# A change to a kernel

A Trainium2 kernel in raw Bass. Each change is traced through the code before it is run; then its result is given, and at the end why.

## The inputs

From the reference program:

~~~python
D_MODEL = 1024
BATCH = 1
SEQ = 2048
DEPTH = 2
M_HEADS = 4
M_DHV = D_MODEL // M_HEADS
M_DHQK = M_DHV // 2
M_QK = M_HEADS * M_DHQK
M_V = M_HEADS * M_DHV
M_PROJ = 2 * M_QK + 2 * M_V + 2 * M_HEADS
CHUNK = 64
CONV_W = 3
N_MLSTM_LAYERS = (DEPTH + 1) // 2
N_CONV_LAYERS = DEPTH // 2
N_EXPERTS = 16
N_GROUPS = 4
EXPERTS_PER_GROUP = N_EXPERTS // N_GROUPS
TOP_K = 2
D_EXPERT = D_MODEL // 2
EPS = 1e-6
kernel_name = "hybrid_mlstm_shortconv_grouped_moe_adaln"
_drawn_inputs = setup_inputs
def setup_inputs(seed: int = 0) -> dict:
    key = jax.random.key(seed)
    ks = jax.random.split(key, 24)
    D = D_MODEL
    f32 = jnp.float32
    nrm = lambda k, shape, s: jax.random.normal(k, shape, f32) * s
    b_gates = jnp.concatenate([
        nrm(ks[7], (N_MLSTM_LAYERS, M_HEADS), 0.1),
        3.0 + nrm(ks[8], (N_MLSTM_LAYERS, M_HEADS), 0.5)], axis=-1)
    return {
        "x": nrm(ks[0], (BATCH, SEQ, D), 1.0),
        "c": nrm(ks[1], (BATCH, D), 1.0),
        "norm1_g": 1.0 + nrm(ks[2], (DEPTH, D), 0.02),
        "norm2_g": 1.0 + nrm(ks[3], (DEPTH, D), 0.02),
        "w_ada": nrm(ks[4], (DEPTH, D, 6 * D), 0.5 * D ** -0.5),
        "b_ada": nrm(ks[5], (DEPTH, 6 * D), 0.02),
        "m_w_in": nrm(ks[6], (N_MLSTM_LAYERS, D, M_PROJ), D ** -0.5),
        "m_b_gates": b_gates,
        "m_norm_g": 1.0 + nrm(ks[9], (N_MLSTM_LAYERS, M_V), 0.02),
        "m_w_out": nrm(ks[10], (N_MLSTM_LAYERS, M_V, D), M_V ** -0.5),
        "c_w_in": nrm(ks[11], (N_CONV_LAYERS, D, 3 * D), D ** -0.5),
        "c_conv_w": nrm(ks[12], (N_CONV_LAYERS, CONV_W, D), CONV_W ** -0.5),
        "c_conv_b": nrm(ks[13], (N_CONV_LAYERS, D), 0.02),
        "c_w_out": nrm(ks[14], (N_CONV_LAYERS, D, D), D ** -0.5),
        "w_router": nrm(ks[15], (D, N_EXPERTS), D ** -0.5),
        "b_router": nrm(ks[16], (N_EXPERTS,), 0.01),
        "e_w_gate": nrm(ks[17], (DEPTH, N_EXPERTS, D, D_EXPERT), D ** -0.5),
        "e_w_up": nrm(ks[18], (DEPTH, N_EXPERTS, D, D_EXPERT), D ** -0.5),
        "e_w_down": nrm(ks[19], (DEPTH, N_EXPERTS, D_EXPERT, D), D_EXPERT ** -0.5),
        "final_g": 1.0 + nrm(ks[20], (D,), 0.02),
    }
def setup_inputs(seed=0):
    import zlib
    import numpy as np
    out = dict(_drawn_inputs(seed))
    spreads = {}
    factors = {'m_norm_g': 3.358, 'c_conv_b': 4.148, 'final_g': 2.956}
    for name, (base, spread) in spreads.items():
        noise = np.random.default_rng([zlib.crc32(name.encode()), seed]).standard_normal(out[name].shape)
        drawn = base * np.exp(spread * noise) if base else spread * noise
        out[name] = __import__('jax').numpy.asarray(drawn.astype(out[name].dtype))
    for name, factor in factors.items():
        out[name] = (out[name] * factor).astype(out[name].dtype)
    return out
~~~

## The kernel

This version passes the check below. Parts that the changes do not touch are left out, as marked.

~~~python
import concourse.bass as bass
from concourse import mybir
from contextlib import ExitStack
F32 = mybir.dt.float32
F32R = mybir.dt.float32r
I32 = mybir.dt.int32
ACT = mybir.ActivationFunctionType
ALU = mybir.AluOpType
AX = mybir.AxisListType
P = 128
D = 1024
T = 2048
KT = D // P
NT = T // P
HALF = 512
NBLK = T // HALF
HEADS = 4
DQK = 128
DV = 256
NCOL = 3 * D
# ... lines 21 to 24 left out
DE = 512
FT = DE // P
MAX_TILES = 48
# ... lines 28 to 33 stand in the diff
    def __enter__(self):
        self.stack.__enter__()
        return self
# ... lines 37 to 40 left out
    def sb(self, name, shape, dt=F32):
        return self.stack.enter_context(self.nc.sbuf_tensor(f"{self.name}_{name}", shape, dt))
    def ps(self, name, shape):
        return self.stack.enter_context(self.nc.psum_tensor(f"{self.name}_{name}", shape, F32))
    def sem(self, name):
        self.sems.append(self.nc.alloc_semaphore(f"{self.name}_{name}"))
        return self.sems[-1]
# ... lines 48 to 53 left out
def stand(eng, passed):
    eng.sem_inc(passed, 1)
# ... lines 56 to 63 left out
def skewed(eng, step, head=2, behind=2, ahead=1):
# ... lines 65 to 67 left out
    with eng.Fori(head, NT // RING - ahead) as i:
# ... lines 69 to 71 left out
        for s in range(RING):
            step(i, s)
def cols(ap):
# ... lines 75 to 116 stand in the diff
                pool.memset(ident[:, :], 0.0).then_inc(id0, 1)
                pool.wait_ge(id0, 1)
                pool.affine_select(out=ident[:, :], in_=ident[:, :], compare_op=ALU.not_equal, fill=1.0,
                                   base=0, pattern=[[-1, P]], channel_multiplier=1).then_inc(id0, 1)
                pool.wait_ge(id0, 2)
            @block.scalar
# ... lines 123 to 175 stand in the diff
        w_raw = ph.sb("w_raw", [P, RING, KT, P])
        w_hi = ph.sb("w_hi", [P, RING, KT, P], F32R)
        w_lo = ph.sb("w_lo", [P, RING, KT, P], F32R)
        work = ph.sb("work", [P, (11 if combine else 9) * D])
        junk = ph.sb("junk", [P, D])
        view = lambda at, n: work[:, at * D:(at + n) * D]
        xin = view(0, 2).rearrange("p (s d) -> p s d", s=RING)
        row_a = view(2, 2).rearrange("p (s d) -> p s d", s=RING)
        row_b = view(4, 2).rearrange("p (s d) -> p s d", s=RING)
        u = view(9, 2).rearrange("p (s d) -> p s d", s=RING) if combine else row_a
        ng_b = view(10, 1) if combine else view(3, 1)
        scale_b, shift_b, gate_b = view(6, 1), view(7, 1), view(8, 1)
        stage = view(0, 4).rearrange("p (s t) -> p s t", s=RING)
        gate_rows = view(4, 2)
        c_rows = view(4, 2)
# ... lines 191 to 196 left out
        psum_t = ph.ps("psum_t", [P, RING, D])
        psum_o = ph.ps("psum_o", [P, NBLK, HALF])
        mod_in = ph.sem("mod_in")
# ... lines 200 to 204 left out
        passed = ph.sem("passed")
        um_ready = ph.sem("um_ready")
        u_ready = ph.sem("u_ready")
# ... lines 208 to 213 left out
        w_lo_ready = ph.sem("w_lo_ready")
# ... lines 215 to 217 left out
        if combine:
            ys, pos, pair_w, gate_row = combine
# ... lines 220 to 228 left out
        if blank is not None:
            zero = ph.sb("zero", [P, D])
            zero_ready = ph.sem("zero_ready")
            blank_out = ph.sem("blank_out")
        if gates:
            b_gates, gates_t = gates
            gw_raw = ph.sb("gw_raw", [P, KT, 8])
            gw_hi = ph.sb("gw_hi", [P, KT, 8], F32R)
            gw_lo = ph.sb("gw_lo", [P, KT, 8], F32R)
            gbias = ph.sb("gbias", [8, 1])
            gw_in = ph.sem("gw_in")
# ... lines 240 to 245 stand in the diff
            tap = ph.sb("tap", [P, RING, 4])
            taps_in = ph.sem("taps_in")
            tap_ready = ph.sem("tap_ready")
# ... lines 249 to 251 left out
        m_scale, m_shift = 1, 0
        CH = 6 if conv else 2
        if conv:
            kind_at = (D, 2 * D, 0)
            chunk_col = lambda i, q: kind_at[q % 3] + P * (q // 3) + i * (2 * P)
# ... lines 257 to 262 stand in the diff
            def _(sp):
                def load_x(n, s):
                    sp.dma_start(xin[:, s, :], x_src[bass.ds(n * P, P), :]).then_inc(x_in[s], 16)
                def load_w(col, s):
# ... lines 267 to 275 stand in the diff
                if gates:
                    with nc.allow_non_contiguous_dma(reason="eight gate columns"):
                        sp.dma_start(gw_raw[:, :, :], w_in[:, NCOL:NCOL + 8].rearrange("(k p) n -> p k n", p=P)).then_inc(gw_in, 16)
                        sp.dma_start(gbias[0:8, 0:1], b_gates[0, :].rearrange("(n a) -> n a", a=1)).then_inc(gw_in, 16)
                if conv:
# ... lines 281 to 284 left out
                for s in range(RING):
                    load_w(chunk_col(0, s), s)
                def step(i, s):
                    if combine:
                        if live(i, s):
                            sp.wait_ge(x2_ready, upto(i, s))
                            sp.dma_start(x_dst[bass.ds((i * RING + s) * P, P), :], xin[:, s, :]).then_inc(x_out[s], 16)
                        if live(i, s, 1) and live(i, s, -1):
                            sp.wait_ge(x_out[slot(s, -1)], 16 * uses(i, s, -1))
                            sp.wait_ge(um_ready, upto(i, s, -1))
                            load_x(i * RING + (s + 1), slot(s, 1))
                    elif live(i, s, RING):
                        sp.wait_ge(um_ready, upto(i, s))
                        load_x(i * RING + (s + RING), s)
                skewed(sp, step, behind=0)
                def store(i, q):
                    if conv:
                        if q % 3 == 2:
                            j, s = q // 3, (q // 3) % RING
                            sp.wait_ge(y_ready, i * (2 * NBLK) + NBLK * (j + 2))
                            sp.dma_start(out_t[bass.ds(i * (2 * P) + j * P, P), :], stage[:, s, :]).then_inc(out_done[s], 16)
# ... lines 306 to 321 stand in the diff
                    sp.wait_ge(gates_out, 16)
                n_out = (KT if conv else NCHUNK) // RING
                for s in range(RING):
                    sp.wait_ge(out_done[s], 16 * (n_out + 1))
            @block.gpsimd
            def _(pool):
                pool.memset(mhalf[:, :], -0.5).then_inc(const_ready, 1)
                pool.wait_ge(const_ready, 1)
                def gather(n, s, count):
                    pool.tensor_copy(idx[:, s, :], pos[:, :, bass.ds(n, 1)].rearrange("p j a -> p (j a)")).then_inc(idx_ready, 1)
                    pool.wait_ge(idx_ready, count)
                    stand(pool, passed)
                    for j, dst in enumerate((row_a, row_b)):
                        pool.indirect_dma_start(dst[:, s, :], None, ys, bass.IndirectOffsetOnAxis(ap=idx[:, s, j:j + 1], axis=0)).then_inc(rows_in[s], 16)
                def step(i, s):
                    if combine and live(i, s, RING):
                        pool.wait_ge(x2_ready, upto(i, s))
                        gather(i * RING + (s + RING), s, upto(i, s, RING))
                    if live(i, s):
                        pool.wait_ge(ssq_ready, upto(i, s, 1))
                        stand(pool, passed)
# ... lines 343 to 345 left out
                    if live(i, s, UM):
                        pool.wait_ge(um_ready, upto(i, s, UM))
                        pool.tensor_tensor(u[:, slot(s, UM), :], u[:, slot(s, UM), :], shift_b, ALU.add).then_inc(u_ready, 1)
                if combine:
                    gather(0, 0, 1)
                    gather(1, 1, 2)
                pool.wait_ge(mod_ready, 1)
# ... lines 353 to 368 stand in the diff
                    act.wait_ge(wr_in[s], loaded)
                    if blocks is not None:
                        act.wait_ge(blk_done, blocks)
# ... lines 372 to 376 left out
                def step(i, s):
                    if live(i, s):
                        if combine:
# ... lines 380 to 384 left out
                    if live(i, s, HI):
                        act.wait_ge(tr_done, upto(i, s, HI))
                        act.activation(u_hi[:, :, bass.ds((i * RING + (s + HI)) * P, P)],
                                       psum_t[:, slot(s, HI), :].rearrange("p (k t) -> p k t", k=KT), ACT.Copy).then_inc(hi_done, 1)
                    if combine and live(i, s, 1):
                        weigh(i, s, 1)
                if combine:
# ... lines 392 to 394 left out
                if gates:
# ... lines 396 to 398 left out
                if combine:
                    for s in range(RING):
                        act.wait_ge(x_out[s], 16 * (NT // RING))
                def body(i, q, more):
                    if conv:
                        if q % 3 == 0:
                            j = q // 3
                            for b in range(NBLK):
                                act.wait_ge(y_ready, i * (2 * NBLK) + NBLK * j + b + 1)
                                act.wait_ge(blk_done, i * (CH * NBLK) + NBLK * q + b + 1)
                                act.activation(c_rows[:, b * HALF:(b + 1) * HALF], psum_o[:, b, :], ACT.Copy).then_inc(ev_act, 1)
                    else:
                        act.wait_ge(out_done[q % RING], 16 * i + 16)
                        for b in range(NBLK):
                            act.wait_ge(blk_done, i * (CH * NBLK) + NBLK * q + b + 1)
# ... lines 414 to 424 stand in the diff
                        act.activation(gate_rows[0:8, b * HALF:(b + 1) * HALF], psum_o[0:8, b, :], ACT.Identity, bias=gbias[0:8, 0:1]).then_inc(gates_ev, 1)
            @block.vector
            def _(dve):
                dve.sem_inc(lo_done, RING)
                dve.wait_ge(mod_in, 48)
                dve.scalar_tensor_tensor(out=scale_b, in0=scale_b, scalar=1.0, in1=ng_b,
                                         op0=ALU.add, op1=ALU.mult).then_inc(mod_ready, 1)
                dve.wait_ge(mod_ready, 1)
                if conv:
                    dve.sem_inc(y_ready, NBLK)
                def weights(i, s, n):
                    dve.tensor_copy(wts[:, slot(s, n), :], pair_w[:, :, bass.ds(i * RING + (s + n), 1)].rearrange("p j a -> p (j a)")).then_inc(wts_ready, 1)
                def split_w(n1, s):
                    dve.wait_ge(w_hi_ready, n1)
                    dve.tensor_tensor(w_lo[:, s, :, :], w_raw[:, s, :, :], w_hi[:, s, :, :].bitcast(F32), ALU.subtract).then_inc(w_lo_ready, 1)
                def low(i, s):
                    if live(i, s, LO):
                        dve.wait_ge(hi_done, upto(i, s, LO + RING))
                        dst = bass.ds((i * RING + (s + LO)) * P, P)
                        dve.tensor_tensor(u_lo[:, :, dst], psum_t[:, slot(s, LO), :].rearrange("p (k t) -> p k t", k=KT),
                                          u_hi[:, :, dst].bitcast(F32), ALU.subtract).then_inc(lo_done, 1)
                def step(i, s):
                    if combine and live(i, s):
# ... lines 448 to 453 left out
                    if combine:
                        low(i, s)
                    if combine and live(i, s):
# ... lines 457 to 461 left out
                    if live(i, s, UM):
                        n = slot(s, UM)
                        dve.wait_ge(rstd_ready, upto(i, s, UM))
                        if combine:
# ... lines 466 to 468 left out
                        dve.scalar_tensor_tensor(out=u[:, n, :], in0=xin[:, n, :], scalar=rstd[:, n:n + 1], in1=scale_b,
                                                 op0=ALU.mult, op1=ALU.mult).then_inc(um_ready, 1)
                    if not combine:
                        low(i, s)
                if combine:
# ... lines 474 to 477 left out
                if gates:
# ... lines 479 to 481 left out
                if conv:
# ... lines 483 to 486 left out
                def body(i, q, more):
                    if conv:
                        j, kind = q // 3, q % 3
                        n0 = i * (2 * NBLK) + NBLK * j
                        if kind == 0:
                            dve.tensor_copy(tap[:, j, :], taps[:, bass.ds(i * 2 + j, 1), :].rearrange("p a j -> p (a j)")).then_inc(tap_ready, 1)
                        if kind == 1:
                            for b in range(NBLK):
                                cs, at = c_rows[:, b * HALF:(b + 1) * HALF], b * HALF
                                dve.wait_ge(ev_act, n0 + (NBLK + b + 1))
                                dve.wait_ge(blk_done, i * (CH * NBLK) + NBLK * q + b + 1)
                                dve.tensor_tensor(z_rows[:, 2 + at:2 + at + HALF], cs, psum_o[:, b, :], ALU.mult).then_inc(z_ready, 1)
                            for b in range(NBLK):
                                cs, at = c_rows[:, b * HALF:(b + 1) * HALF], b * HALF
                                if b == 0:
                                    dve.wait_ge(tap_ready, i * 2 + (j + 1))
                                    dve.wait_ge(z_ready, n0 + (NBLK + 1))
                                dve.tensor_scalar(cs, z_rows[:, 2 + at:2 + at + HALF], tap[:, j, 2:3], tap[:, j, 3:4],
                                                  ALU.mult, ALU.add).then_inc(zc_ready, 1)
                                for m, o in ((1, 1), (0, 0)):
                                    dve.wait_ge(zc_ready, i * (2 * NBLK * 3) + 3 * (NBLK * j + b) + 2 - m)
                                    dve.scalar_tensor_tensor(out=cs, in0=z_rows[:, o + at:o + at + HALF], scalar=tap[:, j, m:m + 1],
                                                             in1=cs, op0=ALU.mult, op1=ALU.add).then_inc(zc_ready, 1)
                        if kind == 2:
                            dve.wait_ge(out_done[j], 16 * i + 16)
                            dve.wait_ge(zc_ready, i * (2 * NBLK * 3) + 3 * NBLK * (j + 1))
                            for b in range(NBLK):
                                dve.wait_ge(blk_done, i * (CH * NBLK) + NBLK * q + b + 1)
                                dve.tensor_tensor(stage[:, j, b * HALF:(b + 1) * HALF], c_rows[:, b * HALF:(b + 1) * HALF], psum_o[:, b, :],
# ... lines 516 to 526 stand in the diff
                    for s in range(RING):
                        n1 = i * RING + (s + 1)
                        pe.wait_ge(u_ready, n1)
                        pe.wait_ge(hi_done, n1)
                        pe.wait_ge(lo_done, n1)
                        for k in range(KT):
                            last = pe.transpose(psum_t[:, s, k * P:(k + 1) * P], u[:, s, k * P:(k + 1) * P], ident[:, :])
                        last.then_inc(tr_done, 1)
                pe.wait_ge(hi_done, NT + RING)
                pe.wait_ge(lo_done, NT + RING)
                def block_of(b, rows, wh, wl):
                    ts = slice(b * HALF, (b + 1) * HALF)
                    for k in range(KT):
                        last = split_mm(pe, psum_o[0:rows, b, :], (wh[:, k, :], wl[:, k, :]),
                                        (u_hi[:, k, ts], u_lo[:, k, ts]), k == 0, k == KT - 1)
                    last.then_inc(blk_done, 1)
                    return last
                def body(i, q):
                    pe.wait_ge(w_lo_ready, i * CH + (q + 1))
                    for b in range(NBLK):
                        if conv:
                            n0 = i * (2 * NBLK) + NBLK * (q // 3) + b + 1
                            if q % 3 == 0:
                                pe.wait_ge(y_ready, n0)
                            elif q % 3 == 1:
                                pe.wait_ge(ev_act, n0 + NBLK)
                            else:
                                pe.wait_ge(z_ready, n0 + 1)
# ... lines 555 to 561 stand in the diff
                    pe.wait_ge(gw_ready, 2)
                    for b in range(NBLK):
                        pe.wait_ge(ev_act, NCHUNK * NBLK + b + 1)
                        block_of(b, 8, gw_hi, gw_lo)
def mlstm(nc, proj_t, gates_t, gate_d, norm_g, h_t, ident):
    HC = HEADS * NT
    V1 = DV + 1
    SCALE = float(DQK) ** -0.5
    with Phase(nc, "rec") as ph:
# ... lines 571 to 577 left out
        ones = ph.sb("ones", [HC, P])
# ... lines 579 to 610 left out
        ps_k = ph.ps("ps_k", [P, HEADS, P])
        ps_v = ph.ps("ps_v", [P, KT, P])
# ... lines 613 to 625 left out
        passed = ph.sem("passed")
# ... lines 627 to 660 left out
        with ph.block() as block:
            @block.sync
            def _(sp):
                src = lambda r: gates_t[r:r + HEADS, :].rearrange("h (c t) -> (h c) t", t=P)
# ... lines 665 to 670 left out
                def load_bc(c, s):
                    src = rows_d.rearrange("(h c) a -> c h a", h=HEADS)[bass.ds(c, 1), :, :].to_broadcast([P, HEADS, 2 * P])
# ... lines 673 to 707 left out
            def _(pool):
# ... lines 709 to 869 left out
            def _(pe):
# ... lines 871 to 873 left out
                for a, src in enumerate((g, wk, enm)):
                    last = pe.transpose(ps_s[:, a, 0:HC], src[:, :], ident[0:HC, 0:HC])
                last.then_inc(tok_tr, 1)
                def prepare(i, s, n, first=False):
# ... lines 878 to 882 left out
                    for h in range(HEADS):
                        last = pe.transpose(ps_k[:, h, :], pt[:, q, HEADS + h, :], ident[:, :])
                    last.then_inc(k_tr, 1)
                    for h in range(HEADS):
                        last = pe.matmul(ps_s[:, h, :], pt[:, q, HEADS + h, :], pt[:, q, h, :], start=True, stop=True)
# ... lines 888 to 891 left out
                    for r in range(KT):
                        last = pe.transpose(ps_v[:, r, :], pt[:, q, KT + r, :], ident[:, :])
# ... lines 894 to 907 left out
                def transpose_out(i, s, n):
                    pe.wait_ge(hn_ready, upto(i, s, n))
                    pe.wait_ge(val_ready, upto(i, s, 1) if live(i, s, 1) else NT)
                    for r in range(KT):
                        last = pe.transpose(ps_v[:, r, :], numer[:, slot(s, n), r // 2, (r % 2) * P:(r % 2 + 1) * P], ident[:, :])
# ... lines 913 to 925 left out
def out_proj(nc, layer, h_t, w_out, x_src, x_dst, u_dst, norm_g, mod_rows, w_router, logits, ident):
    WS = 4
    with Phase(nc, f"out{layer}") as ph:
# ... lines 929 to 943 left out
        scale_b = ph.sb("scale_b", [P, D])
        shift_b = ph.sb("shift_b", [P, D])
# ... lines 946 to 949 left out
        psum_o = ph.ps("psum_o", [P, RING, D])
        psum_t = ph.ps("psum_t", [P, D])
        psum_r = ph.ps("psum_r", [P, RING, E])
        mod_in = ph.sem("mod_in")
        mod_ready = ph.sem("mod_ready")
        w_in = [ph.sem(f"w_in{s}") for s in range(WS)]
        wr_in = ph.sem("wr_in")
        w_hi_ready = ph.sem("w_hi_ready")
        w_lo_ready = ph.sem("w_lo_ready")
# ... lines 959 to 969 left out
        passed = ph.sem("passed")
        um_ready = ph.sem("um_ready")
        u_ready = ph.sem("u_ready")
# ... lines 973 to 981 left out
        with ph.block() as block:
            @block.sync
            def _(sp):
                def load_h(n, s):
                    sp.dma_start(h_raw[:, s, :, :], h_t[:, bass.ds(n * P, P)].rearrange("(k p) t -> p k t", p=P)).then_inc(h_in[s], 16)
                def load_x(n, s):
                    sp.dma_start(xin[:, s, :], x_src[bass.ds(n * P, P), :]).then_inc(x_in[s], 16)
                load_h(0, 0)
                for k in range(KT):
                    if k >= WS:
                        sp.wait_ge(w_lo_ready, k - WS + 1)
                    sp.dma_start(w_raw[:, k % WS, :], w_out[k * P:(k + 1) * P, :]).then_inc(w_in[k % WS], 16)
                    if k == 0:
# ... lines 995 to 1001 stand in the diff
                    sp.dma_start(wr_raw[:, :, :], w_router.rearrange("(k p) e -> p k e", p=P)).then_inc(wr_in, 16)
                for s in range(RING):
                    sp.wait_ge(h_lo_ready, s + 1)
                    load_h(RING + s, s)
                def step(i, s, more_x, more_h):
# ... lines 1007 to 1010 left out
                    sp.dma_start(x_dst[bass.ds(i * (RING * P) + s * P, P), :], xo[:, s, :]).then_inc(x_out[s], 16)
# ... lines 1012 to 1014 left out
                    sp.wait_ge(u_ready, n)
                    sp.dma_start(u_dst[bass.ds(i * (RING * P) + s * P, P), :], u[:, s, :]).then_inc(u_out[s], 16)
                with sp.Fori(0, LAST - 1) as i:
# ... lines 1018 to 1026 left out
            def _(pool):
# ... lines 1028 to 1030 left out
                with pool.Fori(0, NT // RING) as i:
                    for s in range(RING):
                        n = upto(i, s)
                        pool.wait_ge(ssq_ready, n)
                        stand(pool, passed)
# ... lines 1036 to 1038 left out
                        pool.wait_ge(um_ready, n)
                        pool.tensor_tensor(u[:, s, :], u[:, s, :], shift_b[:, :], ALU.add).then_inc(u_ready, 1)
            @block.scalar
            def _(act):
                for s in range(RING):
                    act.sem_inc(x_out[s], 16)
                    act.sem_inc(u_out[s], 16)
                act.sem_inc(logits_ready, RING)
# ... lines 1047 to 1090 left out
            def _(dve):
# ... lines 1092 to 1141 left out
            def _(pe):
                def project(i, s, h, first=False):
# ... lines 1144 to 1147 left out
                    hs = slice(h * HALF, (h + 1) * HALF)
                    for k in range(KT):
                        if first and s == 0 and h == 0:
                            pe.wait_ge(w_lo_ready, k + 1)
                        last = split_mm(pe, psum_o[:, s, hs], (h_hi[:, s, k, :], h_lo[:, s, k, :]),
# ... lines 1153 to 1155 left out
                def transpose_u(i, s, n, slot):
                    pe.wait_ge(u_ready, upto(i, s, n))
                    pe.wait_ge(u_lo_ready, upto(i, s, n - 1))
                    for k in range(KT):
                        last = pe.transpose(psum_t[:, k * P:(k + 1) * P], u[:, slot, k * P:(k + 1) * P], ident[:, :])
# ... lines 1161 to 1195 left out
        ones = ph.sb("ones", [P, P])
        before = ph.sb("before", [P, P])
# ... lines 1198 to 1344 left out
def experts(nc, layer, u_src, w_gate, w_up, w_down, starts, tok_idx, ys, ident):
# ... lines 1346 to 1348 left out
    RAW = 6
    with Phase(nc, f"ex{layer}") as ph:
# ... lines 1351 to 1371 left out
        passed = ph.sem("passed")
# ... lines 1373 to 1389 left out
        with ph.block() as block:
# ... lines 1391 to 1434 left out
                def store(t):
                    act.wait_ge(down_done, t + 1)
                    act.wait_ge(out_done, t * 16 + 16)
                    act.activation(out[:, :], ps_o[:, :], ACT.Copy).then_inc(out_ready, 1)
                    act.wait_ge(out_ready, t + 1)
                    act.dma_start(ys[bass.ds(t * P, P), :], out[:, :]).then_inc(out_done, 16)
# ... lines 1441 to 1496 left out
            def _(pe):
                def transpose_rows(t):
                    pe.wait_ge(rows_in, t * 16 + 16)
                    for k in range(KT):
                        last = pe.transpose(ps_u[:, k * P:(k + 1) * P], rows[:, k * P:(k + 1) * P], ident[:, :])
                    last.then_inc(tr_done, 1)
                def up_or_gate(e, which, t):
                    for k in range(KT):
# ... lines 1505 to 1508 left out
                        last = split_mm(pe, ps_g[:, which, :], (u_hi[:, k, :], u_lo[:, k, :]), (w_hi[:, c, ws], w_lo[:, c, ws]), k == 0, k == KT - 1)
                    return last
                def tile(e, t):
# ... lines 1512 to 1516 left out
                    for f in range(FT):
                        last = pe.transpose(ps_a[:, f * P:(f + 1) * P], a[:, f * P:(f + 1) * P], ident[:, :])
# ... lines 1519 to 1521 left out
                    for h in range(2):
                        hs = slice(h * HALF, (h + 1) * HALF)
                        for f in range(FT):
# ... lines 1525 to 1527 left out
                            last = split_mm(pe, ps_o[:, hs], (a_hi[:, f, :], a_lo[:, f, :]), (w_hi[:, c, hs], w_lo[:, c, hs]), f == 0, f == FT - 1)
                    last.then_inc(down_done, 1)
                pe.wait_ge(idx_ready, 1)
                for h in range(2):
                    last = pe.matmul(ps_o[:, h * HALF:(h + 1) * HALF], ident[:, :], out[:, h * HALF:(h + 1) * HALF], start=True, stop=True)
# ... lines 1533 to 1538 left out
def final(nc, x_src, ys, pos, pair_w, gate_row, final_g, out):
    with Phase(nc, "fin") as ph:
# ... lines 1541 to 1565 left out
        passed = ph.sem("passed")
# ... lines 1567 to 1569 left out
        with ph.block() as block:
            @block.sync
            def _(sp):
# ... lines 1573 to 1589 left out
            def _(pool):
# ... lines 1591 to 1612 left out
            def _(act):
                for s in range(RING):
                    act.sem_inc(y_out[s], 16)
                act.sem_inc(ssq_ready, 1)
# ... lines 1617 to 1630 left out
            def _(dve):
                def weights(i, s, n):
                    dve.tensor_copy(wts[:, slot(s, n), :], pair_w[:, :, bass.ds(i * RING + (s + n), 1)].rearrange("p j a -> p (j a)")).then_inc(wts_ready, 1)
# ... lines 1634 to 1653 left out
                weights(0, 0, 0)
                dve.wait_ge(vec_in, 32)
                skewed(dve, step)
# ... lines 1657 to 1663 stand in the diff
    ys = dram("ys", (MAX_TILES * P, D))
    proj_t = dram("proj_t", (NCOL, T))
    gates_t = dram("gates_t", (2 * HEADS, T))
    h_t = dram("h_t", (D, T))
    gate_d = (dram("ends_d", (HEADS * NT, 2)), dram("seq_d", (HEADS * NT, 1)), dram("rows_d", (HEADS * NT, 2 * P)), dram("decay_d", (HEADS * NT, 1)))
    with ExitStack() as ctx:
        sb = lambda name, shape, dt=F32: ctx.enter_context(nc.sbuf_tensor(name, shape, dt))
        ident = sb("ident", [P, P])
        logits = sb("logits", [P, NT, E])
        pos = sb("pos", [P, 2, NT], I32)
# ... lines 1674 to 1692 stand in the diff
    import numpy as _np
    import concourse.bacc as _bacc
    from concourse.bass_utils import run_bass_kernel_spmd as _run
# ... lines 1696 to 1705 left out
~~~

## The check

Each version is built for the chip and then run in the instruction-level simulator with its race detector on. The run must end, and the outputs must be finite and agree with the reference within bounds. A version can fail by a data race, a semaphore race, a deadlock, NaN or inf, wrong values, a read of memory that it has not written, or a refusal by the build. The simulator fills memory that was never written with NaN and refuses most reads of bytes that still belong to an earlier tile. The race detector takes semaphore waits and drains, with what follows from them, as order. Queue order serves between TensorE's matmuls and transposes, except in the row-tile case below; on another engine it does not order a compute instruction's write after an earlier compute instruction's read, whatever the distance. It also counts as data races, when nothing orders them, two engines on one PSUM bank and 32-partition quadrant, reads included; two matmuls from different row tiles of one tiling mode into one bank and quadrant; and two Pool instructions in which different Q7 cores both read or both write the same 16 partitions, the cores being counted from each operand's start partition. A wait on an engine's compute instruction covers its earlier compute instructions. Most reads of SBUF or PSUM bytes last written under another tensor's name are refused, padding included.

## Change 1, to the kernel above

~~~diff
--- before.py
+++ after.py
@@ -28,6 +28,9 @@
 EPS = 1e-6
 BIG = 1e30
 RING = 2
+MOD_L = 6
+MOD_ROWS = 2 * MOD_L
+ADA_FIRST = 2
 class Phase:
     def __init__(self, nc, name):
         self.nc, self.name, self.stack, self.sems = nc, name, ExitStack(), []
@@ -75,42 +78,38 @@
     return ap.rearrange("(k p) -> p k", p=P)
 def rowcast(ap):
     return ap.to_broadcast([P, ap.shape[1]])
-def adaln(nc, c, w_ada, b_ada, mod_rows, ident):
+def adaln(nc, c, w_ada, b_ada, mod_rows, cond, ones, ident):
     with Phase(nc, "ada") as ph:
         ccol = ph.sb("ccol", [P, KT])
         sig = ph.sb("sig", [P, KT])
-        cond = ph.sb("cond", [P, KT])
-        ones = ph.sb("ones", [P, 1])
-        w = ph.sb("w", [P, RING, KT, D])
-        bias = ph.sb("bias", [1, RING, D])
-        acc = ph.sb("acc", [P, RING, D])
-        row = ph.sb("row", [1, RING, D])
-        psum = ph.ps("psum", [P, RING, D])
+        w = ph.sb("w", [P, ADA_FIRST, KT, D])
+        acc = ph.sb("acc", [P, ADA_FIRST, D])
+        row = ph.sb("row", [1, ADA_FIRST, D])
+        psum = ph.ps("psum", [P, ADA_FIRST, D])
         c_in = ph.sem("c_in")
-        w_in = [ph.sem(f"w_in{s}") for s in range(RING)]
+        b_in = ph.sem("b_in")
+        w_in = [ph.sem(f"w_in{k}") for k in range(KT)]
         sig_ready = ph.sem("sig_ready")
         cond_ready = ph.sem("cond_ready")
         ones_ready = ph.sem("ones_ready")
         mac = ph.sem("mac")
-        w_used = ph.sem("w_used")
-        acc_ready = ph.sem("acc_ready")
         sum_ready = ph.sem("sum_ready")
         row_ready = ph.sem("row_ready")
-        row_out = [ph.sem(f"row_out{s}") for s in range(RING)]
+        row_out = ph.sem("row_out")
         id0 = ph.sem("id0")
-        GR = 6
         with ph.block() as block:
             @block.sync
             def _(sp):
                 with nc.allow_non_contiguous_dma(reason="4 KB vector laid over the partitions"):
                     sp.dma_start(ccol[:, :], cols(c[0, :])).then_inc(c_in, 16)
-                for layer in range(2):
-                    with sp.Fori(0, GR // RING) as i:
-                        for s in range(RING):
-                            sp.wait_ge(w_used, RING * i + (layer * GR + s + 1))
-                            src = w_ada[layer, :, bass.ds((RING * i + s) * D, D)]
-                            sp.dma_start(w[:, s, :, :], src.rearrange("(k p) n -> p k n", p=P)).then_inc(w_in[s], 16)
-                            sp.dma_start(bias[0:1, s, :], b_ada[layer:layer + 1, bass.ds((RING * i + s) * D, D)]).then_inc(w_in[s], 16)
+                for g in range(ADA_FIRST):
+                    for k in range(KT):
+                        sp.dma_start(w[:, g, k, :], w_ada[0, k * P:(k + 1) * P, g * D:(g + 1) * D]).then_inc(w_in[k], 16)
+                    sp.dma_start(row[0:1, g, :], b_ada[0:1, g * D:(g + 1) * D]).then_inc(b_in, 16)
+                for g in range(ADA_FIRST):
+                    sp.wait_ge(row_ready, g + 1)
+                    sp.dma_start(mod_rows[g:g + 1, :], row[0:1, g, :]).then_inc(row_out, 16)
+                sp.wait_ge(row_out, 16 * ADA_FIRST)
             @block.gpsimd
             def _(pool):
                 pool.memset(ones[:, :], 1.0).then_inc(ones_ready, 1)
@@ -123,53 +122,34 @@
             def _(act):
                 act.wait_ge(c_in, 16)
                 act.activation(sig[:, :], ccol[:, :], ACT.Sigmoid).then_inc(sig_ready, 1)
-                for s in range(RING):
-                    act.sem_inc(row_out[s], 16)
-                for layer in range(2):
-                    with act.Fori(0, GR // RING) as i:
-                        for s in range(RING):
-                            act.wait_ge(row_ready, RING * i + (layer * GR + s + 1))
-                            act.dma_start(mod_rows[layer, bass.ds(RING * i + s, 1), :], row[0:1, s, :]).then_inc(row_out[s], 16)
-                for s in range(RING):
-                    act.wait_ge(row_out[s], 16 * (GR + 1))
             @block.vector
             def _(dve):
-                dve.sem_inc(w_used, RING)
                 dve.wait_ge(sig_ready, 1)
                 dve.tensor_tensor(cond[:, :], ccol[:, :], sig[:, :], ALU.mult).then_inc(cond_ready, 1)
                 dve.wait_ge(cond_ready, 1)
-                for layer in range(2):
-                    with dve.Fori(0, GR // RING) as i:
-                        for s in range(RING):
-                            dve.wait_ge(w_in[s], 32 * i + 32 * (layer * (GR // RING) + 1))
-                            for k in range(KT):
-                                if k == 0:
-                                    ins = dve.tensor_scalar(acc[:, s, :], w[:, s, k, :], cond[:, k:k + 1], None, ALU.mult)
-                                else:
-                                    dve.wait_ge(mac, (KT - 1) * (RING * i) + (KT - 1) * (layer * GR + s) + k)
-                                    ins = dve.scalar_tensor_tensor(out=acc[:, s, :], in0=w[:, s, k, :], scalar=cond[:, k:k + 1],
-                                                                   in1=acc[:, s, :], op0=ALU.mult, op1=ALU.add)
-                                if k < KT - 1:
-                                    ins.then_inc(mac, 1)
-                            ins.then_inc(acc_ready, 1)
-                            dve.wait_ge(acc_ready, RING * i + (layer * GR + s + 1))
-                            dve.wait_ge(sum_ready, RING * i + (layer * GR + s + 1))
-                            dve.wait_ge(row_out[s], 16 * i + 16 * (layer * (GR // RING) + 1))
-                            dve.tensor_tensor(row[0:1, s, :], psum[0:1, s, :], bias[0:1, s, :], ALU.add).then_inc(row_ready, 1)
-                            dve.wait_ge(row_ready, RING * i + (layer * GR + s + 1))
-                            dve.sem_inc(w_used, 1)
+                for g in range(ADA_FIRST):
+                    for k in range(KT):
+                        dve.wait_ge(w_in[k], 16 * (g + 1))
+                        if k == 0:
+                            dve.tensor_scalar(acc[:, g, :], w[:, g, k, :], cond[:, k:k + 1], None, ALU.mult).then_inc(mac, 1)
+                        else:
+                            dve.wait_ge(mac, g * KT + k)
+                            dve.scalar_tensor_tensor(out=acc[:, g, :], in0=w[:, g, k, :], scalar=cond[:, k:k + 1],
+                                                     in1=acc[:, g, :], op0=ALU.mult, op1=ALU.add).then_inc(mac, 1)
+                dve.wait_ge(b_in, 16 * ADA_FIRST)
+                for g in range(ADA_FIRST):
+                    dve.wait_ge(sum_ready, g + 1)
+                    dve.tensor_tensor(row[0:1, g, :], psum[0:1, g, :], row[0:1, g, :], ALU.add).then_inc(row_ready, 1)
             @block.tensor
             def _(pe):
                 pe.wait_ge(ones_ready, 1)
-                for layer in range(2):
-                    with pe.Fori(0, GR // RING) as i:
-                        for s in range(RING):
-                            pe.wait_ge(acc_ready, RING * i + (layer * GR + s + 1))
-                            for h in range(2):
-                                last = pe.matmul(psum[0:1, s, h * HALF:(h + 1) * HALF], ones[:, 0:1],
-                                                 acc[:, s, h * HALF:(h + 1) * HALF], start=True, stop=True)
-                            last.then_inc(sum_ready, 1)
-def in_proj(nc, layer, x_src, x_dst, norm_g, mod_rows, w_in, out_t, ident, combine=None, gates=None, conv=None, blank=None):
+                for g in range(ADA_FIRST):
+                    pe.wait_ge(mac, (g + 1) * KT)
+                    for h in range(2):
+                        last = pe.matmul(psum[0:1, g, h * HALF:(h + 1) * HALF], ones[:, 0:1],
+                                         acc[:, g, h * HALF:(h + 1) * HALF], start=True, stop=True)
+                    last.then_inc(sum_ready, 1)
+def in_proj(nc, layer, x_src, x_dst, norm_g, mod_rows, w_in, out_t, ident, combine=None, gates=None, conv=None, blank=None, ada=None):
     with Phase(nc, f"in{layer}") as ph:
         u_hi = ph.sb("u_hi", [P, KT, T], F32R)
         u_lo = ph.sb("u_lo", [P, KT, T], F32R)
@@ -240,6 +220,17 @@
             gw_ready = ph.sem("gw_ready")
             gates_ev = ph.sem("gates_ev")
             gates_out = ph.sem("gates_out")
+        if ada:
+            w_ada, b_ada, cond, ones = ada
+            ada_w = (view(6, 1), view(7, 1))
+            ada_acc = view(8, 1)
+            ada_row = ph.sb("ada_row", [1, D])
+            ada_in = [ph.sem(f"ada_in{s}") for s in range(RING)]
+            bias_in = ph.sem("bias_in")
+            mac = ph.sem("mac")
+            sum_ready = ph.sem("sum_ready")
+            row_ready = ph.sem("row_ready")
+            row_out = ph.sem("row_out")
         if conv:
             conv_w, conv_b = conv
             taps = ph.sb("taps", [P, KT, 4])
@@ -257,6 +248,7 @@
         else:
             chunk_col = lambda i, q: i * (CH * P) + q * P
         BODIES = NCHUNK // CH
+        LOOPED = MOD_ROWS - ADA_FIRST if ada else BODIES - 1
         UM, HI, LO = (-1, -2, -3) if combine else (0, -1, -1)
         with ph.block() as block:
             @block.sync
@@ -267,9 +259,9 @@
                     src = w_in[:, bass.ds(col, P)].rearrange("(k p) n -> p k n", p=P)
                     sp.dma_start(w_raw[:, s, :, :], src).then_inc(wr_in[s], 16)
                 load_x(0, 0)
-                sp.dma_start(scale_b, rowcast(mod_rows[layer, m_scale:m_scale + 1, :])).then_inc(mod_in, 16)
+                sp.dma_start(scale_b, rowcast(mod_rows[MOD_L * layer + m_scale:MOD_L * layer + m_scale + 1, :])).then_inc(mod_in, 16)
                 sp.dma_start(ng_b, rowcast(norm_g[layer:layer + 1, :])).then_inc(mod_in, 16)
-                sp.dma_start(shift_b, rowcast(mod_rows[layer, m_shift:m_shift + 1, :])).then_inc(mod_in, 16)
+                sp.dma_start(shift_b, rowcast(mod_rows[MOD_L * layer + m_shift:MOD_L * layer + m_shift + 1, :])).then_inc(mod_in, 16)
                 if combine:
                     sp.dma_start(gate_b, rowcast(gate_row)).then_inc(gate_in, 16)
                 load_x(1, 1)
@@ -306,16 +298,21 @@
                     else:
                         sp.wait_ge(ev_act, i * (CH * NBLK) + NBLK * (q + 2))
                         sp.dma_start(out_t[bass.ds(i * (CH * P) + q * P, P), :], stage[:, q % RING, :]).then_inc(out_done[q % RING], 16)
-                with sp.Fori(0, BODIES - 1) as i:
+                def body(i, more):
                     for q in range(CH):
-                        sp.wait_ge(w_lo_ready, i * CH + (q + 1))
-                        load_w(chunk_col(i, q + 2), q % RING)
+                        if more or q + 2 < CH:
+                            sp.wait_ge(w_lo_ready, i * CH + (q + 1))
+                            load_w(chunk_col(i, q + 2), q % RING)
                         store(i, q)
-                for q in range(CH):
-                    if q + 2 < CH:
-                        sp.wait_ge(w_lo_ready, (BODIES - 1) * CH + (q + 1))
-                        load_w(chunk_col(BODIES - 1, q + 2), q % RING)
-                    store(BODIES - 1, q)
+                with sp.Fori(0, LOOPED) as i:
+                    body(i, True)
+                    if ada:
+                        sp.wait_ge(row_ready, i + 2)
+                        sp.dma_start(mod_rows[bass.ds(i + ADA_FIRST, 1), :], ada_row[0:1, :]).then_inc(row_out, 16)
+                for i in range(LOOPED, BODIES):
+                    body(i, i < BODIES - 1)
+                if ada:
+                    sp.wait_ge(row_out, 16 * (LOOPED + 1))
                 if gates:
                     sp.wait_ge(gates_ev, NBLK)
                     sp.dma_start(gates_t[:, :], gate_rows[0:8, :]).then_inc(gates_out, 16)
@@ -353,16 +350,33 @@
                 if blank is not None:
                     pool.memset(zero[:, :], 0.0).then_inc(zero_ready, 1)
                 skewed(pool, step)
+                if ada:
+                    def load_group(layer, g, j):
+                        pool.wait_ge(row_out, j * 16 + 16)
+                        stand(pool, passed)
+                        pool.dma_start(ada_row[0:1, :], b_ada[layer:layer + 1, bass.ds(g * D, D)]).then_inc(bias_in, 16)
+                        for k in range(KT):
+                            pool.wait_ge(mac, j * KT + (k + 1))
+                            stand(pool, passed)
+                            pool.dma_start(ada_w[k % RING], w_ada[layer, k * P:(k + 1) * P, bass.ds(g * D, D)]).then_inc(ada_in[k % RING], 16)
+                    pool.wait_ge(um_ready, NT)
+                    pool.wait_ge(u_ready, NT)
+                    with pool.Fori(ADA_FIRST, MOD_L) as g:
+                        load_group(0, g, g - ADA_FIRST)
+                    with pool.Fori(0, MOD_L) as g:
+                        load_group(1, g, g + (MOD_L - ADA_FIRST))
                 if blank is not None:
                     pool.wait_ge(zero_ready, 1)
-                    for a in range(MAX_TILES):
-                        pool.dma_start(blank[a * P:(a + 1) * P, :], zero[:, :]).then_inc(blank_out, 16)
+                    with pool.Fori(0, MAX_TILES) as a:
+                        pool.dma_start(blank[bass.ds(a * P, P), :], zero[:, :]).then_inc(blank_out, 16)
                     pool.wait_ge(blank_out, 16 * MAX_TILES)
             @block.scalar
             def _(act):
                 act.sem_inc(hi_done, RING)
                 act.sem_inc(ev_act, NBLK)
                 act.sem_inc(ssq_ready, 1)
+                if ada:
+                    act.sem_inc(row_out, 16)
                 for s in range(RING):
                     act.sem_inc(out_done[s], 16)
                 def split_w(blocks, loaded, s):
@@ -414,11 +428,12 @@
                             act.activation(stage[:, q % RING, b * HALF:(b + 1) * HALF], psum_o[:, b, :], ACT.Copy).then_inc(ev_act, 1)
                     if more:
                         split_w(i * (CH * NBLK) + NBLK * (q + 1), i * (16 * CH // RING) + 16 * (q // RING + 2), q % RING)
-                with act.Fori(0, BODIES - 1) as i:
+                with act.Fori(0, LOOPED) as i:
                     for q in range(CH):
                         body(i, q, True)
-                for q in range(CH):
-                    body(BODIES - 1, q, q + 2 < CH)
+                for i in range(LOOPED, BODIES):
+                    for q in range(CH):
+                        body(i, q, i < BODIES - 1 or q + 2 < CH)
                 if gates:
                     for b in range(NBLK):
                         act.wait_ge(blk_done, NCHUNK * NBLK + b + 1)
@@ -516,11 +531,30 @@
                                                   ALU.mult).then_inc(y_ready, 1)
                     if more:
                         split_w(i * CH + (q + 3), q % RING)
-                with dve.Fori(0, BODIES - 1) as i:
+                def add_rows(j, k):
+                    dve.wait_ge(ada_in[k % RING], j * (16 * KT // RING) + 16 * (k // RING + 1))
+                    if k == 0:
+                        dve.tensor_scalar(ada_acc, ada_w[0], cond[:, 0:1], None, ALU.mult).then_inc(mac, 1)
+                    else:
+                        dve.wait_ge(mac, j * KT + (k + 2))
+                        dve.scalar_tensor_tensor(out=ada_acc, in0=ada_w[k % RING], scalar=cond[:, k:k + 1], in1=ada_acc,
+                                                 op0=ALU.mult, op1=ALU.add).then_inc(mac, 1)
+                if ada:
+                    dve.sem_inc(mac, RING)
+                    dve.sem_inc(row_ready, 1)
+                with dve.Fori(0, LOOPED) as i:
                     for q in range(CH):
+                        if ada:
+                            for k in range(q * KT // CH, (q + 1) * KT // CH):
+                                add_rows(i, k)
                         body(i, q, True)
-                for q in range(CH):
-                    body(BODIES - 1, q, q + 2 < CH)
+                    if ada:
+                        dve.wait_ge(sum_ready, i + 1)
+                        dve.wait_ge(bias_in, i * 16 + 16)
+                        dve.tensor_tensor(ada_row[0:1, :], psum_t[0:1, 0, :], ada_row[0:1, :], ALU.add).then_inc(row_ready, 1)
+                for i in range(LOOPED, BODIES):
+                    for q in range(CH):
+                        body(i, q, i < BODIES - 1 or q + 2 < CH)
             @block.tensor
             def _(pe):
                 with pe.Fori(0, NT // RING) as i:
@@ -555,7 +589,17 @@
                         else:
                             pe.wait_ge(ev_act, i * (CH * NBLK) + NBLK * q + b + 1)
                         block_of(b, P, w_hi[:, q % RING], w_lo[:, q % RING])
-                with pe.Fori(0, BODIES) as i:
+                with pe.Fori(0, LOOPED) as i:
+                    for q in range(CH):
+                        body(i, q)
+                    if ada:
+                        pe.wait_ge(mac, i * KT + (KT + RING))
+                        pe.wait_ge(row_ready, i + 1)
+                        for h in range(2):
+                            hs = slice(h * HALF, (h + 1) * HALF)
+                            last = pe.matmul(psum_t[0:1, 0, hs], ones[:, 0:1], ada_acc[:, hs], start=True, stop=True)
+                        last.then_inc(sum_ready, 1)
+                with pe.Fori(LOOPED, BODIES) as i:
                     for q in range(CH):
                         body(i, q)
                 if gates:
@@ -995,7 +1039,7 @@
                         load_h(1, 1)
                 load_x(0, 0)
                 for g, dst in ((2, gate_b), (3, shift_b), (4, scale_b)):
-                    sp.dma_start(dst[:, :], rowcast(mod_rows[layer, g:g + 1, :])).then_inc(mod_in, 16)
+                    sp.dma_start(dst[:, :], rowcast(mod_rows[MOD_L * layer + g:MOD_L * layer + g + 1, :])).then_inc(mod_in, 16)
                 sp.dma_start(ng_b[:, :], rowcast(norm_g[layer:layer + 1, :])).then_inc(mod_in, 16)
                 load_x(1, 1)
                 with nc.allow_non_contiguous_dma(reason="64 KB router"):
@@ -1657,7 +1701,7 @@
 def trunk(nc, x, c, norm1_g, norm2_g, w_ada, b_ada, m_w_in, m_b_gates, m_norm_g, m_w_out,
           c_w_in, c_conv_w, c_conv_b, c_w_out, w_router, b_router, e_w_gate, e_w_up, e_w_down, final_g, out):
     dram = lambda name, shape: nc.dram_tensor(name, shape, F32, kind="Internal").ap()
-    mod_rows = dram("mod_rows", (2, 6, D))
+    mod_rows = dram("mod_rows", (MOD_ROWS, D))
     x1 = dram("x1", (T, D))
     x2 = dram("x2", (T, D))
     u2 = dram("u2", (T, D))
@@ -1674,19 +1718,22 @@
         pair_w = sb("pair_w", [P, 2, NT])
         starts = sb("starts", [1, E + 1], I32)
         tok_idx = sb("tok_idx", [P, MAX_TILES], I32)
-        adaln(nc, c, w_ada, b_ada, mod_rows, ident)
+        cond = sb("cond", [P, KT])
+        ones = sb("ones", [P, 1])
+        adaln(nc, c, w_ada, b_ada, mod_rows, cond, ones, ident)
         for layer in range(2):
             if layer == 0:
-                in_proj(nc, 0, x[0, :, :], None, norm1_g, mod_rows, m_w_in[0, :, :], proj_t, ident, gates=(m_b_gates, gates_t), blank=ys)
+                in_proj(nc, 0, x[0, :, :], None, norm1_g, mod_rows, m_w_in[0, :, :], proj_t, ident, gates=(m_b_gates, gates_t), blank=ys,
+                        ada=(w_ada, b_ada, cond, ones))
                 mlstm(nc, proj_t, gates_t, gate_d, m_norm_g, h_t, ident)
                 out_proj(nc, 0, h_t, m_w_out[0, :, :], x[0, :, :], x1, u2, norm2_g, mod_rows, w_router, logits, ident)
             else:
                 in_proj(nc, 1, x1, x2, norm1_g, mod_rows, c_w_in[0, :, :], h_t, ident,
-                        combine=(ys, pos, pair_w, mod_rows[0, 5:6, :]), conv=(c_conv_w, c_conv_b))
+                        combine=(ys, pos, pair_w, mod_rows[MOD_L - 1:MOD_L, :]), conv=(c_conv_w, c_conv_b))
                 out_proj(nc, 1, h_t, c_w_out[0, :, :], x2, x1, u2, norm2_g, mod_rows, w_router, logits, ident)
             routing(nc, layer, logits, b_router, pos, pair_w, starts, tok_idx)
             experts(nc, layer, u2, e_w_gate, e_w_up, e_w_down, starts, tok_idx, ys, ident)
-        final(nc, x1, ys, pos, pair_w, mod_rows[1, 5:6, :], final_g, out)
+        final(nc, x1, ys, pos, pair_w, mod_rows[MOD_ROWS - 1:MOD_ROWS, :], final_g, out)
 _INS = ["x", "c", "norm1_g", "norm2_g", "w_ada", "b_ada", "m_w_in", "m_b_gates", "m_norm_g", "m_w_out",
         "c_w_in", "c_conv_w", "c_conv_b", "c_w_out", "w_router", "b_router", "e_w_gate", "e_w_up", "e_w_down", "final_g"]
 def kernel(**inputs):
~~~

### Trace

1. The diff in its order.
- Constants: `MOD_L=6`, `MOD_ROWS=12`, `ADA_FIRST=2`.
- `adaln`, buffers: handles groups 0 and 1 of layer 0. `w[P,2,KT,D]`, `acc`, `row` and `psum` have two slots; semaphores include `b_in`, `w_in[k]` (eight), `mac`, `row_out`.
- `adaln`, engines: SP loads and stores, DVE accumulates, PE sums over partitions, the ACT store loop is gone.
- `in_proj` with `ada`: `ada_w` = views 6 and 7, `ada_acc` = view 8, `ada_row`, six semaphore kinds, `LOOPED`.
- `in_proj`, SP: flattened `mod_rows` indices, body split, row store.
- `in_proj`, Pool: `load_group`, and `blank` as a Fori.
- `in_proj`, ACT, DVE, PE: loops split at `LOOPED`; DVE `add_rows`; PE sums into `psum_t[0:1,0]`.
- `out_proj`, `trunk`: flat rows, persistent `cond` and `ones`.

2. Row numbering. `in_proj` reads rows 0 and 1 for layer 0, and 6 and 7 for layer 1. `out_proj` reads 2, 3, 4 and 8, 9, 10. The combine gate is row 5 and the final gate row 11. `adaln` writes 0 and 1, and the SP store writes `i + ADA_FIRST` for ten trips, 2 to 11. Pool's j=0..3 are layer 0 groups 2..5, and j=4..9 are layer 1 groups 0..5, so row 6 is layer 1 group 0. The indices agree.

3. `adaln` loads. SP runs `for g`, then `for k`, with `dma_start(w[:, g, k, :], ...).then_inc(w_in[k], 16)`. No wait stands anywhere in this loop. For k=0 it issues g=0, seven more weight loads, the bias, then g=1 with the same `w_in[0]`. Final value per semaphore: 32.

4. The waiter is DVE: `dve.wait_ge(w_in[k], 16 * (g + 1))`. For g=0, k=0 the threshold is 16. Does anything keep the g=1 load from adding to `w_in[0]` before the g=0 load has added its full 16? The former kernel held a load back with `sp.wait_ge(w_used, ...)`; that wait is removed. The remaining SP waits, on `row_ready` and `row_out`, come after all sixteen loads. The g=1 load of k=0 is therefore free to be in flight beside the g=0 one.

5. Can 16 be composed from both? Each slice has 128 partitions, so each load spreads over 16 DMA engines with one increment per engine. The Trainium skill's page "DMA: Bandwidth & Descriptors" states that engines finish independently, that completion is not FIFO per issuing engine, and that two in-flight DMAs sharing a semaphore can satisfy an intermediate threshold before the first has landed. Eight engines finishing both loads and eight finishing neither give 16. Issue from the one SP queue does not close it. DVE could then read `w[:,0,0,:]` partly unwritten. Distinct destination slots protect the writes, not the wait. At g=1 the threshold 32 is the full total and is sound. The first finding is an ambiguous wait on `w_in[k]` at 16, for every k.

6. Other `adaln` semaphores. `b_in` is waited at 32, its total. `row_out` is waited at 32, its total. DVE's `mac` is 1 after g=0,k=0 and the next wait is `0*8+1`; for g=1,k=1 the wait is 9 and nine are done. PE waits 8 and 16. `row` is bias-loaded before DVE adds in place, and SP stores after `row_ready`. These counts close.

7. `in_proj` weight slots. DVE primes `mac` with 2. Pool's j=0 waits are 1, 2, 3: k=2 needs the k=0 use (value 3). At j=9, k=7 it waits 80, met after the k=5 use (2+72+6=80). DVE's k=1 wait is `j*8+3`, reached after k=0. `ada_in[0]` at j=0, k=2 wants 32, and the k=2 load is issued only after the k=0 load was consumed, so only one is in flight per semaphore. This is the gating that step 4 lacks.

8. Who owned views 6 to 8? `scale_b` is read by DVE until `um_ready` 16, and `shift_b` by Pool until `u_ready` 16; Pool waits for both. View 8 is `gate_b`, loaded only in combine. `stage` is views 0 to 3 and `gate_rows` 4 and 5, so they do not overlap. `cond` and `ones` keep their own persistent names, with `adaln` writing them.

9. `ada_row` and `row_out`. ACT primes 16, and Pool j=0 waits 16. SP's first store needs `row_ready` 2, hence `bias_in` 16, hence Pool past its wait, so increments are ordered. SP ends at `16*11`. DVE waits `bias_in` at `16*i+16`, one in flight.

10. PSUM. PE has passed `hi_done` and `lo_done` at 18 before touching `psum_t`. At trip i it waits `row_ready` i+1, which follows DVE's read in trip i-1. `ada_acc` is overwritten only after `sum_ready`. The `psum_o` work is in a separate four-bank tensor. The one-row matmuls start with `start=True`, so the old transposes do not matter.

11. Trips and cycles. The tails cover the remaining bodies once for both layers. At i=5, DVE's end needs PE trip 5, which needs `w_lo_ready` 12, supplied in DVE trip 4. SP's trip-end wait comes after its loads and stores. Pool needs only the SP store of trip i-1. No cycle appears. `blank_out` is waited at its full 768.

12. Weighing. The in-loop streaming in `in_proj` closes by counts. The `adaln` wait at 16 does not: two unordered DMAs raise each `w_in[k]`, and the ambiguity is in the program structure on every schedule, in the first phase. The forecast is a semaphore race there, with a possible early read of `w` as its consequence. The remaining doubt is whether the detector accepts same-queue DMAs as ordered.

Verdict before the run: it fails with a semaphore race (chance of passing: 15 in 100).

### Result

The version failed with a semaphore race.

~~~text
SemaphoreRace: DVE (I-95) waits for semaphore $102 ada_w_in0 >= 16, which can be met by SP (I-53) (incremented it to 16) and also by SP (I-62) (incremented it to 32): on hardware the wait may pass after either.
~~~

## Trying a fix

Steps 4 and 5 found this fault: DVE's wait on ada_w_in0 at 16 is the g=0, k=0 wait; SP (I-53) is that slice's load, SP (I-62) the g=1 load. The repair gives each of the sixteen loads its own semaphore, so both groups stay in flight.

~~~diff
--- before.py
+++ after.py
@@ -89,5 +89,5 @@
         c_in = ph.sem("c_in")
         b_in = ph.sem("b_in")
-        w_in = [ph.sem(f"w_in{k}") for k in range(KT)]
+        w_in = [[ph.sem(f"w_in{g}_{k}") for k in range(KT)] for g in range(ADA_FIRST)]
         sig_ready = ph.sem("sig_ready")
         cond_ready = ph.sem("cond_ready")
@@ -105,5 +105,5 @@
                 for g in range(ADA_FIRST):
                     for k in range(KT):
-                        sp.dma_start(w[:, g, k, :], w_ada[0, k * P:(k + 1) * P, g * D:(g + 1) * D]).then_inc(w_in[k], 16)
+                        sp.dma_start(w[:, g, k, :], w_ada[0, k * P:(k + 1) * P, g * D:(g + 1) * D]).then_inc(w_in[g][k], 16)
                     sp.dma_start(row[0:1, g, :], b_ada[0:1, g * D:(g + 1) * D]).then_inc(b_in, 16)
                 for g in range(ADA_FIRST):
@@ -130,5 +130,5 @@
                 for g in range(ADA_FIRST):
                     for k in range(KT):
-                        dve.wait_ge(w_in[k], 16 * (g + 1))
+                        dve.wait_ge(w_in[g][k], 16)
                         if k == 0:
                             dve.tensor_scalar(acc[:, g, :], w[:, g, k, :], cond[:, k:k + 1], None, ALU.mult).then_inc(mac, 1)
~~~

Each w_in[g][k] now receives one DMA's 16 increments, so a wait at 16 has one meaning. b_in and row_out are waited at their totals of 32. Eight more semaphores fit by the printed lists. The in_proj counts for mac, ada_in, bias_in and row_out close when recounted. What remains is a fault in in_proj that the first message hid, perhaps one resting on lines left out. Chance of passing: 85 in 100.

The patched version passed the check.

The run confirms that the message's race is gone and that no second fault shows in the simulator; the patched version was not run on a chip. The patch cures the fault: each of the sixteen loads has its own semaphore, waited at its full count. It adds no wait and gives up no overlap between the loads; its cost is eight more semaphores. The semaphore lists are printed only in part, so they do not show that the eight more fit; that they fit is shown by the build, which accepted them. The printed code shows no other place to mend.

## Why change 1 failed

The deciding rule is in the message, and the Trainium skill's page "DMA: Bandwidth & Descriptors" says the same: engines finish independently, so two DMAs in flight on one semaphore can fill an intermediate threshold. The old kernel also reused `w_in[s]`, but `sp.wait_ge(w_used, ...)` held each reload until DVE had finished with the slot. A chip would be exposed too: per-engine increments from both loads can sum to 16 while part of `w[:, 0, k, :]` has not landed.

The trace in hindsight. The forecast was right. Steps 3 to 5 decided it: no wait in the load loop, a threshold of 16 below the total of 32, and per-engine increments from two loads. Recounted: the g=1 wait at 32 is the full total; PE waits on `mac` at 8 and 16 in `adaln`; in `in_proj` Pool's last `mac` wait is 80, met as 2+72+6, and SP ends on `row_out` at 176. One sentence of step 11 is too narrow: Pool does not need only the SP store of trip i-1, since `load_group` also waits on `mac` for DVE's uses, as step 7 counts. This closes no cycle, because no such use waits for the load that it releases. Step 12's doubt, whether same-queue DMAs count as ordered, is settled: the message treats both SP increments as able to meet the wait. The patched version keeps the `in_proj` streaming of steps 7 to 11 and passed, so no second fault showed there in the simulator.

To carry over. When a change drops the wait that spaced DMA loads, check every semaphore shared by loads now in flight together: a wait below their combined total does not identify which load has landed, even with separate destinations and one issuing queue.
